# A change to a kernel

A Trainium2 kernel in Tile for eight cores. Each change is traced through the code before it is run; then its result is given, and at the end why.

## The inputs

From the reference program:

~~~python
D_MODEL = 1024
BATCH = 1
SEQ = 512
DEPTH = 2
A_HEADS = 4
A_HEAD_DIM = 256
A_WIDTH = A_HEADS * A_HEAD_DIM
A_CHUNK = 64
CONV_WIDTH = 4
B_GROUPS = 4
B_GROUP_DIM = 256
B_WIDTH = B_GROUPS * B_GROUP_DIM
POOL_WINDOWS = (2, 4, 8, 16)
C_HEADS = 16
C_HEAD_DIM = 64
C_WIDTH = C_HEADS * C_HEAD_DIM
KV_RANK = 256
IDX_HEADS = 4
IDX_DIM = 64
TOP_K_MAX = 256
Q_BLOCK = 128
NUM_BUCKETS = 32
MAX_DISTANCE = 128
EPS = 1e-6
N_EVEN = (DEPTH + 1) // 2
N_ODD = DEPTH // 2
EVEN_SPLITS = (A_WIDTH, A_WIDTH, A_WIDTH, A_WIDTH, A_WIDTH, 2 * A_HEADS, B_WIDTH, B_WIDTH)
EVEN_IN = sum(EVEN_SPLITS)
ODD_SPLITS = (C_WIDTH, KV_RANK, IDX_HEADS * IDX_DIM, IDX_DIM, IDX_HEADS, C_WIDTH)
ODD_IN = sum(ODD_SPLITS)
kernel_name = 'hybrid_mlstm_pool_dsa_gated'
_drawn_inputs = setup_float32
def setup_float32(seed: int = 0) -> dict:
    key = jax.random.key(0)
    ks = jax.random.split(key, 20)
    nrm = jax.random.normal
    f32 = jnp.float32
    b_i = 0.1 * nrm(ks[4], (N_EVEN, A_HEADS), f32)
    b_f = jnp.linspace(3.0, 6.0, A_HEADS, dtype=f32)[None] + 0.1 * nrm(ks[5], (N_EVEN, A_HEADS), f32)
    return {
        'x': nrm(ks[0], (BATCH, SEQ, D_MODEL), f32),
        'e_norm': 1.0 + 0.02 * nrm(ks[1], (N_EVEN, D_MODEL), f32),
        'e_w_in': nrm(ks[2], (N_EVEN, D_MODEL, EVEN_IN), f32) * D_MODEL ** -0.5,
        'e_conv': nrm(ks[3], (N_EVEN, CONV_WIDTH, 2 * A_WIDTH), f32) * CONV_WIDTH ** -0.5,
        'e_b_if': jnp.concatenate([b_i, b_f], axis=-1),
        'e_g_head': 1.0 + 0.02 * nrm(ks[6], (N_EVEN, A_HEADS, A_HEAD_DIM), f32),
        'e_w_pool': nrm(ks[7], (N_EVEN, B_GROUPS, B_GROUP_DIM, B_GROUP_DIM), f32) * B_GROUP_DIM ** -0.5,
        'e_s_pool': 1.0 + 0.02 * nrm(ks[8], (N_EVEN, B_WIDTH), f32),
        'e_w_out': nrm(ks[9], (N_EVEN, A_WIDTH + B_WIDTH, D_MODEL), f32) * (A_WIDTH + B_WIDTH) ** -0.5,
        'o_norm': 1.0 + 0.02 * nrm(ks[10], (N_ODD, D_MODEL), f32),
        'o_w_in': nrm(ks[11], (N_ODD, D_MODEL, ODD_IN), f32) * D_MODEL ** -0.5,
        'o_g_kv': 1.0 + 0.02 * nrm(ks[12], (N_ODD, KV_RANK), f32),
        'o_w_uk': nrm(ks[13], (N_ODD, KV_RANK, C_WIDTH), f32) * KV_RANK ** -0.5,
        'o_w_uv': nrm(ks[14], (N_ODD, KV_RANK, C_WIDTH), f32) * KV_RANK ** -0.5,
        'o_g_q': 1.0 + 0.02 * nrm(ks[15], (N_ODD, C_HEAD_DIM), f32),
        'o_g_k': 1.0 + 0.02 * nrm(ks[16], (N_ODD, C_HEAD_DIM), f32),
        'o_w_out': nrm(ks[17], (N_ODD, C_WIDTH, D_MODEL), f32) * C_WIDTH ** -0.5,
        'rel_bias': 0.5 * nrm(ks[18], (NUM_BUCKETS, C_HEADS), f32),
    }
def setup_float32(seed=0):
    import zlib
    import numpy as np
    out = dict(_drawn_inputs(seed))
    spreads = {}
    factors = {'e_norm': 2.727,
     'e_g_head': 5.667,
     'e_s_pool': 6.663,
     'o_norm': 5.295,
     'o_g_kv': 8.0,
     'o_g_q': 8.0,
     'o_g_k': 8.0}
    for name, (base, spread) in spreads.items():
        noise = np.random.default_rng([zlib.crc32(name.encode()), seed]).standard_normal(out[name].shape)
        drawn = base * np.exp(spread * noise) if base else spread * noise
        out[name] = __import__('jax').numpy.asarray(drawn.astype(out[name].dtype))
    for name, factor in factors.items():
        out[name] = (out[name] * factor).astype(out[name].dtype)
    return out
def setup_inputs():
    return {k: jnp.asarray(v).astype(jnp.bfloat16) for k, v in setup_float32(0).items()}
~~~

## The kernel

This version passes the check below. Parts that the changes do not touch are left out, as marked.

~~~python
import math
from contextlib import ExitStack
import ml_dtypes
import numpy as np
import concourse.bass as bass
from concourse import mybir
from concourse.libnrt import (
    TRN2_NUM_CORES_PER_NODE,
    PhysicalAddress,
    get_dma_mask_from_physical,
    logical_to_physical_core_id,
)
# ... lines 13 to 20 left out
BF = mybir.dt.bfloat16
FH = mybir.dt.float16
# ... lines 23 to 31 left out
def pair_exchange(tc, out, in_):
    with tc.collective(replica_groups=G, shared_outs=[out], sems=2) as cc:
        arrived, passed = cc.sems
        sig = cc.remote_sem_update_broadcast(passed).ins
        for arm in tc.SwitchCoreId([mybir.EngineType.Pool]):
            node = arm.node_id_4 & 1
            me = arm.pa.phys % NODE
# ... lines 39 to 43 left out
            mask = get_dma_mask_from_physical(me, peer)
            assert bin(mask).count("1") == 16
            pa = PhysicalAddress.from_phys(peer)
            cc.remote_dma_fused([
                bass.RemoteDMATransfer(
                    dma_engine_mask=mask,
                    srcs=[in_],
                    dsts=[bass.Dst(out, rid=pa.rid, pnc=pa.pnc, write_sem=arrived.sem)],
                    alu_op=bass.HOSTGEN_ALU_COPY,
# ... lines 53 to 56 left out
def _tables():
# ... lines 58 to 70 left out
    matb = np.ascontiguousarray(np.stack([rev, iia, iib, itop, blk], 1)).astype(bf)
# ... lines 72 to 92 left out
    return ident.astype(bf), matf, matb, onehot.astype(bf), pcore
def kernel(tc, ins, outs):
    nc = tc.nc
    V, A, P, T, SY = nc.vector, nc.scalar, nc.gpsimd, nc.tensor, nc.sync
    ds = bass.ds
# ... lines 98 to 104 left out
    ftab = nc.dram_tensor("ftab", [16, 1024], BF)
    vD = nc.dram_tensor("vD", [512, 1024], FH)
    pid = nc.sync.partition_id()
    ENG = {mybir.EngineType.PE, mybir.EngineType.Activation, mybir.EngineType.DVE}
    with ExitStack() as st:
        st.enter_context(tc.manual_schedule(engines=ENG))
        cp = st.enter_context(tc.sbuf_pool(name="cp", bufs=1))
        wout = cp.tile([128, 16, 1024], BF, name="wout")
        owin = cp.tile([128, 8, 2628], BF, name="owin")
        BT = cp.tile([128, 8, 512], BF, name="BT")
        identb = cp.tile([128, 128], BF, name="identb")
        identh = cp.tile([128, 128], FH, name="identh")
        matb = cp.tile([128, 5, 128], BF, name="matb")
        matf = cp.tile([128, 3, 128], F32, name="matf")
        onesf = cp.tile([128, 128], F32, name="onesf")
        onesb = cp.tile([128, 128], BF, name="onesb")
# ... lines 121 to 125 left out
        xown = cp.tile([128, 1024], BF, name="xown")
        acc = cp.tile([128, 512], F32, name="acc")
        ydA = cp.tile([128, 8, 130], BF, name="ydA")
        ydB = cp.tile([128, 8, 128], BF, name="ydB")
        identf, tri, iif = matf[:, 0, :], matf[:, 1, :], matf[:, 2, :]
        blk = matb[:, 4, :]
        pp = st.enter_context(tc.psum_pool(name="pp", bufs=1))
        turn_ = [0]
# ... lines 134 to 139 stand in the diff
            tj = s0.enter_context(tc.sbuf_pool(name="tj", bufs=2))
            def big():
                return tp.tile([128, 512], F32, tag="big", name="big")
            prow0 = lp.tile([8, 128], BF, name="prow0")
            prow = lp.tile([22, 128], BF, name="prow")
            xs = lp.tile([128, 4, 1024], BF, name="xs")
# ... lines 146 to 153 stand in the diff
            pdst = lp.tile([128, 4, 512], BF, name="pdst")
            usrc = lp.tile([128, 2, 512], BF, name="usrc")
            udst = lp.tile([128, 2, 512], BF, name="udst")
            ysA = lp.tile([128, 8, 130], BF, name="ysA")
            ysB = lp.tile([128, 8, 128], BF, name="ysB")
            warm = psrc[:, 0, :]
            V.memset(psrc[:, 0, :], 0.0)
            x3 = ins["x"][0].rearrange("(j p) d -> p j d", p=128)
            w3 = ins["e_w_in"][0].rearrange("(k p) n -> p k n", p=128)
            wo3 = ins["e_w_out"][0].rearrange("(k p) n -> p k n", p=128)
            ow3 = ins["o_w_in"][0].rearrange("(k p) n -> p k n", p=128)
            def wload(i, base):
                SY.dma_start(out=win[i][:], in_=w3[:, :, ds(base + pid * 128, 128)])
            def after(t, probe):
                P.tensor_copy(out=t, in_=probe)
            SY.dma_start(out=xs[:, 0, :], in_=x3[:, 0, :])
            SY.dma_start(out=identb[:], in_=d_ident[:, :])
# ... lines 171 to 177 stand in the diff
            SY.dma_start(out=prow[4:8, :], in_=ins["e_conv"][0][:, ds(1024 + pid * 128, 128)])
            P.memset(mhalf[:], -0.5)
            P.dma_start(out=bif[:], in_=ins["e_b_if"][0].partition_broadcast(128))
            P.dma_start(out=prow[8:9, :], in_=ins["e_g_head"].rearrange("a h d -> a (h d)"))
            P.dma_start(out=prow[9:10, :], in_=ins["e_s_pool"][:, :])
            P.dma_start(out=prow[10:18, :], in_=ins["o_norm"][0].rearrange("(k p) -> k p", p=128))
            P.dma_start(out=prow[20:22, :], in_=ins["o_g_kv"][0].rearrange("(k p) -> k p", p=128))
            for i in range(2):
                P.dma_start(out=prow[18:19, i * 64:(i + 1) * 64], in_=ins["o_g_q"][:, :])
# ... lines 187 to 199 stand in the diff
            SY.dma_start(out=wp_[:, 0, :], in_=wpl[ds((pid % 2) * 128, 128), :])
            SY.dma_start(out=wp_[:, 1, :], in_=wpl[ds(128 - (pid % 2) * 128, 128), :])
# ... lines 202 to 214 stand in the diff
                junk = tj.tile([128, 1024], BF, tag="junk", name="junk")
                A.activation(junk[:], xs[:, j, :], AF.Square, accum_out=ssx[:, j:j + 1])
            def vsquare(j):
                junk = tj.tile([128, 1024], BF, tag="junk", name="junk")
                V.tensor_tensor_reduce(out=junk[:], in0=xs[:, j, :], in1=xs[:, j, :], op0=ALU.mult, op1=ALU.add,
                                       scale=1.0, scalar=0.0, accum_out=ssx[:, j:j + 1])
# ... lines 221 to 223 left out
            pst = ps([128, 8], BF)
            T.transpose(pst[:], prow0[:], identb[0:8, 0:8])
            V.tensor_copy(out=prm0[:], in_=pst[:])
            def xT(k):
                pt = ps([128, 512], BF)
                for j in range(4):
                    T.transpose(pt[:, j * 128:(j + 1) * 128], xs[:, j, k * 128:(k + 1) * 128], identb[:])
                A.activation(xhi[:, k, :], pt[:], AF.Copy, scale=prm0[:, k:k + 1])
                V.scalar_tensor_tensor(out=xlo[:, k, :], in0=pt[:], scalar=prm0[:, k:k + 1], in1=xhi[:, k, :],
                                       op0=ALU.mult, op1=ALU.subtract)
            def projk(p, i, k):
                T.matmul(p[:], lhsT=win[i][:, k, :], rhs=xhi[:, k, :], start=(k == 0), stop=False)
                T.matmul(p[:], lhsT=win[i][:, k, :], rhs=xlo[:, k, :], start=False, stop=(k == 7))
            def proj(i):
                p = ps([128, 512])
# ... lines 239 to 253 stand in the diff
            gat8 = lp.tile([128, 4, 8], F32, name="gat8")
            gat = lp.tile([128, 4, 2], F32, name="gat")
            half = lp.tile([128, 2], F32, name="half")
# ... lines 257 to 259 left out
            ub = lp.tile([128, 520], F32, name="ub")
            sa = lp.tile([128, 520], F32, name="sa")
            sb = lp.tile([128, 520], F32, name="sb")
# ... lines 263 to 268 stand in the diff
            for k in range(4):
                xT(k)
                if k == 2:
# ... lines 272 to 297 stand in the diff
            V.tensor_reduce(out=gat[:], in_=gat8[:].rearrange("p j (a h) -> p j a h", a=2), axis=AX.X, op=ALU.add)
            fg = gat[:, :, 1]
            A.activation(ab[:], fg, AF.Abs)
            A.activation(ab[:], ab[:], AF.Exp, scale=-1.0)
            A.activation(ab[:], ab[:], AF.Ln, bias=1.0)
            def evac(p, cb, i):
                V.tensor_tensor(out=cb[:, 8:520], in0=p[:], in1=rsB[:], op=ALU.mult)
                c = big()
                A.activation(c[:], cb[:, 8:520], AF.Copy, scale=prm[:, 4 * i + 3:4 * i + 4])
# ... lines 307 to 310 left out
            def tanh(c):
                th = big()
                A.activation(th[:], c[:], AF.Tanh, scale=0.5)
                return th
            def silu_mul(c, th):
                s2 = big()
                V.scalar_tensor_tensor(out=s2[:], in0=th[:], scalar=1.0, in1=c[:], op0=ALU.add, op1=ALU.mult)
                return s2
            def silu_hi(s2, i):
                A.activation(psrc[:, 2 * i, :], s2[:], AF.Copy, scale=(1.0 if i == 0 else 1.0 / 64))
            def silu_lo(s2, i):
                V.scalar_tensor_tensor(out=psrc[:, 2 * i + 1, :], in0=s2[:], scalar=(1.0 if i == 0 else 1.0 / 64),
# ... lines 323 to 328 stand in the diff
            V.tensor_tensor(out=pre[:, 3:4], in0=pre[:, 2:3], in1=lf[:, 2:3], op=ALU.add)
            pk_ = ps([128, 512])
            for k in range(3):
                projk(pk_, 1, k)
            pB = ps([128, 4])
            T.matmul(pB[:], lhsT=tri, rhs=lf[:], start=True, stop=False)
            T.matmul(pB[:], lhsT=onesf[:], rhs=pre[:], start=False, stop=True)
# ... lines 336 to 349 stand in the diff
            for j in range(3):
                tap(ck, cbk, 1, j)
            tk = tanh(ck)
            silu_lo(s2q, 0)
            MB = lp.tile([128, 512], F32, name="MB")
            V.tensor_tensor_scan(out=MB[:], data0=pa[:], data1=mhalf[:, 0:1].to_broadcast([128, 512]), initial=0.0, op0=ALU.max, op1=ALU.max)
# ... lines 356 to 400 stand in the diff
            for gi, sh in enumerate((2, 4, 8)):
                V.scalar_tensor_tensor(out=nxt[:, 8:520], in0=cur[:, 8 - sh:520 - sh], scalar=pcore[:, gi:gi + 1],
                                       in1=cur[:, 8:520], op0=ALU.mult, op1=ALU.add)
                cur, nxt = nxt, cur
            pl_ = big()
            V.scalar_tensor_tensor(out=pl_[:], in0=cur[:, 8:520], scalar=pcore[:, 5:6], in1=ub[:, 8:520],
                                   op0=ALU.mult, op1=ALU.subtract)
            V.tensor_tensor(out=cur[:, 8:24], in0=cur[:, 8:24], in1=pcore[:, 6:22], op=ALU.mult)
            V.tensor_tensor(out=pl_[:, 0:16], in0=cur[:, 8:24], in1=ub[:, 8:24], op=ALU.subtract)
            A.copy(out=usrc[:, 0, :], in_=pl_[:])
            V.tensor_tensor(out=usrc[:, 1, :], in0=pl_[:], in1=usrc[:, 0, :], op=ALU.subtract)
            pair_exchange(tc, udst[:], usrc[:])
            after(wout[0:1, 0, 0:1], udst[0:1, 0, 0:1])
            SY.dma_start(out=wout[:, 0:8, :], in_=wo3[:, 0:8, :])
            V.tensor_tensor(out=mcol[:], in0=pM[:], in1=bcol[:], op=ALU.add)
            A.activation(em[:], mcol[:], AF.Exp, scale=-2.0)
            def gate(p, name):
                z = big()
                V.tensor_tensor(out=z[:], in0=p[:], in1=rsB[:], op=ALU.mult)
                th = big()
                A.activation(th[:], z[:], AF.Tanh, scale=0.5)
# ... lines 422 to 425 left out
            for j in range(4):
                w = 512 - 128 * j
                t0 = 128 * j
                p = ps([128, w])
                n = 0
                for src in (psrc, pdst):
                    for (ki, qi) in ((2, 0), (2, 1), (3, 0)):
                        T.matmul(p[:], lhsT=src[:, ki, t0:t0 + 128], rhs=src[:, qi, t0:512], start=(n == 0),
                                 stop=(n == 5))
                        n += 1
                wf = big()
                V.tensor_tensor(out=wf[:, 0:w], in0=p[:], in1=DT[j][:], op=ALU.mult)
                wh = lp.tile([128, w], BF, name="wh%d" % j)
                wl = lp.tile([128, w], BF, name="wl%d" % j)
                A.copy(out=wh[:], in_=wf[:, 0:w])
# ... lines 441 to 447 stand in the diff
            V.tensor_tensor(out=osc[:], in0=po[:], in1=rsB[:], op=ALU.mult)
            tho = lp.tile([128, 512], F32, name="tho")
            A.activation(tho[:], osc[:], AF.Tanh, scale=0.5)
            pY = ps([128, 512])
            n = 0
            for i, src in enumerate((usrc, udst)):
                for b in range(2):
                    T.matmul(pY[:], lhsT=wp_[:, i, :], rhs=src[:, b, :], start=(n == 0), stop=(n == 3))
                    n += 1
            yb = big()
            V.scalar_tensor_tensor(out=yb[:], in0=pY[:], scalar=half[:, 1:2], in1=szb[:], op0=ALU.mult, op1=ALU.mult)
            def put(y, dst):
                yv = y[:].rearrange("p (s f) -> p s f", s=8)
                A.copy(out=dst[:, :, 0:64], in_=yv)
                V.tensor_tensor(out=dst[:, :, 64:128], in0=yv, in1=dst[:, :, 0:64], op=ALU.subtract)
            put(yb, ysB)
            tile_mesh_alltoall_device(tc, ydB[:], ysB[:], replica_groups=G)
            after(owin[0:1, 0, 0:1], ydB[0:1, 0, 0:1])
            SY.dma_start(out=owin[:, :, 0:1024], in_=ow3[:, :, 0:1024])
            pza = proj(5)
            pQ = ps([128, 4])
            for i in range(4):
                for j in range(i + 1):
                    for wi_, ww in enumerate((WH, WL)):
                        T.matmul(pQ[:, i:i + 1], lhsT=ww[j][:, (i - j) * 128:(i - j + 1) * 128], rhs=onesb[:, 0:1],
                                 start=(j == 0 and wi_ == 0), stop=(j == i and wi_ == 1))
            pN = ps([128, 512])
            n = 0
            for j in range(4):
                for (vv, ww) in ((vhi, WH), (vlo, WH), (vhi, WL)):
# ... lines 478 to 484 left out
            sq = big()
            A.activation(sq[:], ho[:], AF.Square)
# ... lines 487 to 492 stand in the diff
            V.scalar_tensor_tensor(out=ysA[:, :, 128:130].bitcast(F32).rearrange("p (j a) o -> p j (a o)", a=2),
# ... lines 494 to 512 stand in the diff
            P.tensor_tensor(out=ctile[:], in0=ctile[:], in1=io[:], op=ALU.add)
        with ExitStack() as s1:
            lp = s1.enter_context(tc.sbuf_pool(name="mp", bufs=1))
            tp = s1.enter_context(tc.sbuf_pool(name="mt", bufs=2))
# ... lines 517 to 526 stand in the diff
            P.memset(qbd[:], 0.0)
            g2 = lp.tile([128, 1], F32, name="g2")
            P.tensor_tensor(out=g2[:], in0=prm[:, 18:19], in1=prm[:, 19:20], op=ALU.mult)
            P.tensor_scalar(out=g2[:], in0=g2[:], scalar1=0.125, scalar2=None, op0=ALU.mult)
            xf = lp.tile([128, 4, 2, 64], F32, name="xf")
            xn = lp.tile([128, 4, 2, 128], BF, name="xn")
            xnh = lp.tile([128, 4, 2, 64], FH, name="xnh")
            ss1 = lp.tile([128, 1], F32, name="ss1")
            rs1 = lp.tile([128, 1], F32, name="rs1")
            with ExitStack() as s2:
                pst = ps([128, 8])
                T.matmul(pst[:], lhsT=pcore[:, 30:158], rhs=ydA[:, :, 128:130].bitcast(F32).rearrange("p r o -> p (r o)"),
# ... lines 539 to 541 left out
                P.tensor_tensor(out=hsc[:], in0=hsc[:], in1=mhalf[:], op=ALU.pow)
                for h in range(4):
                    p = ps([128, 512])
                    for n in range(2):
                        for i in range(4):
                            r, b = 2 * h + i // 2, i % 2
                            T.matmul(p[n * 64:(n + 1) * 64, :], lhsT=ydA[:, r, b * 64:(b + 1) * 64],
# ... lines 549 to 554 stand in the diff
                for kk in range(4):
                    T.transpose(pts[kk // 2][:, kk % 2, :, :].rearrange("p a f -> p (a f)"),
                                acc[:, kk * 128:(kk + 1) * 128], identf)
                pss = ps([128, 1])
                T.matmul(pss[:], lhsT=iif, rhs=ss1[:], start=True, stop=True)
                for m in range(2):
                    sl = slice(2 * m, 2 * m + 2)
                    V.tensor_tensor(out=xf[:, sl, :, :], in0=pts[m][:],
                                    in1=prm[:, 10:18].rearrange("p (n k) -> p k n", n=2)[:, sl, :].unsqueeze(3).to_broadcast([128, 2, 2, 64]),
                                    op=ALU.mult)
                    A.copy(out=xn[:, sl, :, 0:64], in_=xf[:, sl, :, :])
                A.preload_act_table_set("natural_log_exp_and_others")
                V.tensor_scalar(out=rs1[:], in0=pss[:], scalar1=1.0 / 1024, scalar2=EPS, op0=ALU.mult, op1=ALU.add)
                P.tensor_tensor(out=rs1[:], in0=rs1[:], in1=mhalf[:, 0:1], op=ALU.pow)
# ... lines 569 to 574 stand in the diff
                             start=(k == 0), stop=(k == 7))
                pQI = ps([128, 256])
                def qi_k(k):
                    T.matmul(pQI[:], lhsT=xn[:, k // 2, k % 2, :], rhs=owin[:, (k % 2) * 4 + k // 2, 1280:1536],
# ... lines 579 to 582 left out
                V.tensor_scalar(out=kir[:], in0=pKI[:, 0:64].unsqueeze(1).to_broadcast([128, 2, 64]), scalar1=rs1[:],
                                scalar2=None, op0=ALU.mult)
                wir = lp.tile([128, 4], F32, name="wir")
                A.copy(out=wir[:], in_=pKI[:, 64:68])
                pk = ps([128, 64])
# ... lines 588 to 591 left out
                A.copy(out=qir[:], in_=pQI[:].rearrange("p (h f) -> p h f", h=4).unsqueeze(2).to_broadcast([128, 4, 2, 64]))
                kis_s = lp.tile([128, 128], BF, name="kis_s")
                V.tensor_copy(out=kis_s[:, 0:64], in_=pk[:])
# ... lines 595 to 602 stand in the diff
                             start=True, stop=True)
                pW = ps([128, 4])
                T.matmul(pW[:], lhsT=iif, rhs=wir[:], start=True, stop=True)
                qiT = lp.tile([128, 4, 64], BF, name="qiT")
                V.tensor_copy(out=qiT[:], in_=pq[:])
# ... lines 608 to 620 stand in the diff
                        for k in range(8):
                            T.matmul(p[:, i, :], lhsT=owin[:, k, base + i * 128:base + (i + 1) * 128], rhs=xnh[:, k % 4, k // 4, :],
                                     start=(k == 0), stop=(k == 7))
                    return p
                def rnorm(p, ones, m, width, name):
                    sq_ = tp.tile([128, m, 64], BF, tag="sq%d" % m, name="sq")
                    A.activation(sq_[:], p[:], AF.Square)
                    s = ps([128, 512 if m == 8 else 64])
# ... lines 629 to 632 left out
                            T.matmul(s[:], lhsT=ones, rhs=sq_[:, i, :], start=(i == 0), stop=(i == m - 1))
                    r = lp.tile([128, 512 if m == 8 else 64], F32, name=name)
# ... lines 635 to 641 stand in the diff
                    for hf in range(2):
                        for l in range(2):
                            T.matmul(p[hf * 64:(hf + 1) * 64, :], lhsT=qiT[:, h, :],
                                     rhs=kiG[:, hf * 4:hf * 4 + 4, l * 64:(l + 1) * 64], start=(l == 0), stop=(l == 1))
                    r = tp.tile([128, 256], F32, tag="ri", name="ri")
# ... lines 647 to 652 stand in the diff
                for i in range(2):
                    A.activation(ckf[:, i, :], pC[:, i, :], AF.Copy, scale=prm[:, 20 + i:21 + i])
                P.tensor_tensor(out=ckT[:], in0=ckf[:], in1=rc[:].unsqueeze(1).to_broadcast([128, 2, 64]), op=ALU.mult)
                pK = ps([128, 8, 64])
                for m in range(8):
                    for i in range(2):
                        T.matmul(pK[:, m, :], lhsT=wuk[:, i, m * 128:(m + 1) * 128], rhs=ckT[:, i, :], start=(i == 0),
                                 stop=(i == 1))
                kf = lp.tile([128, 8, 64], F32, name="kf")
                A.copy(out=kf[:], in_=pK[:])
                rk = rnorm(pK, blk, 8, 64, "rk")
                vsend = lp.tile([64, 1024], FH, name="vsend")
                for n in range(2):
                    p = ps([64, 512])
# ... lines 667 to 669 left out
                    A.copy(out=vsend[:, n * 512:(n + 1) * 512], in_=p[:])
                ksend = lp.tile([128, 512], FH, name="ksend")
                P.tensor_tensor(out=ksend[:], in0=kf[:].rearrange("p a f -> p (a f)"), in1=rk[:], op=ALU.mult)
                kG = lp.tile([128, 8, 512], FH, name="kG")
                with tc.collective(replica_groups=G, shared_outs=[kG[:], vD[:, :]], sems=2) as cc:
                    i2 = cc.remote_dma_broadcast_einops(vD[:, :], vsend[:], remote_sem=cc.sems[1], repeat="R p f -> S (R p) f")
                    i1 = cc.remote_dma_broadcast_einops(kG[:], ksend[:], remote_sem=cc.sems[0], repeat="R p f -> S p R f")
                    cc.wait_inc(cc.sems[1], i2, acquire=[vD[:, :]])
# ... lines 678 to 683 stand in the diff
                rq = rnorm(pQ, blk, 8, 64, "rq")
                rq3 = rq[:].rearrange("p (a f) -> p a f", a=8)
                for a in range(2):
                    h_ = slice(a * 64, a * 64 + 64)
                    P.tensor_tensor(out=qbd[h_, :, a * 64:a * 64 + 64], in0=qf[h_, :, :], in1=rq3[h_, :, :], op=ALU.mult)
                pZ = colproj(1604, 8)
                zt = lp.tile([128, 8, 64], F32, name="zt")
                zs = lp.tile([128, 8, 64], F32, name="zs")
                A.activation(zs[:], pZ[:], AF.Copy, scale=0.5)
                A.activation(zt[:], pZ[:], AF.Tanh, scale=0.5)
                szT = lp.tile([128, 8, 64], F32, name="szT")
                P.tensor_tensor(out=szT[:], in0=zt[:], in1=zs[:], op=ALU.mult)
                P.tensor_tensor(out=szT[:], in0=szT[:], in1=zs[:], op=ALU.add)
# ... lines 697 to 713 left out
                mb = lp.tile([128, 256], BF, name="mb")
                V.tensor_scalar(out=mb[:], in0=sc[:], scalar1=th[:], scalar2=-1e30, op0=ALU.is_lt, op1=ALU.mult)
# ... lines 716 to 725 stand in the diff
                T.matmul(LT[i][:, 0:256], lhsT=matb[:, 1, :], rhs=mb[:], start=False, stop=False)
                T.matmul(LT[i][:, 256:512], lhsT=matb[:, 2, :], rhs=mb[:], start=False, stop=True)
            NM, SM, PT, ST, PO = {}, {}, {}, {}, {}
            def rmax(i):
                NM[i] = tp.tile([128, 1], F32, tag="nm", bufs=4, name="nm")
                V.tensor_reduce(out=NM[i][:], in_=LT[i][:], axis=AX.X, op=ALU.max, negate=True)
            def expo(i):
                PE_[i] = tp.tile([128, 512], FH, tag="pe", bufs=3, name="pe")
                SM[i] = tp.tile([128, 1], F32, tag="sm", bufs=4, name="sm")
                A.activation(PE_[i][:], LT[i][:], AF.Exp, bias=NM[i][:], accum_out=SM[i][:])
            def diag(i):
                V.reciprocal(out=SM[i][:], in_=SM[i][:])
                DG[i] = tp.tile([128, 128], FH, tag="dg", bufs=3, name="dg")
                V.tensor_scalar(out=DG[i][:], in0=identh[:], scalar1=SM[i][:], scalar2=None, op0=ALU.mult)
            def turn(i):
                PT[i] = bank(5 + i % 2, [128, 4, 128])
                for j in range(4):
                    T.matmul(PT[i][:, j, :], lhsT=PE_[i][:, j * 128:(j + 1) * 128], rhs=DG[i][:], start=True, stop=True)
            def copy(i):
                ST[i] = tp.tile([128, 4, 128], FH, tag="sT", name="sT")
                A.copy(out=ST[i][:], in_=PT[i][:])
            def values(i):
                PO[i] = bank(7, [128, 128])
# ... lines 749 to 751 left out
            def gated(i):
                for a in range(2):
                    h_ = slice(a * 64, a * 64 + 64)
# ... lines 755 to 766 stand in the diff
            rmax(1)
            diag(0)
            for s in range(10):
# ... lines 770 to 773 left out
                if s < 8:
                    turn(s)
# ... lines 776 to 794 stand in the diff
                for n in range(2):
                    cc.wait_inc(cc.sems[n], inc[n], acquire=[fG[n][hs[n]]])
            for n in range(2):
                (SY if n else A).dma_start(
                    out=out[0].rearrange("(r t) d -> t r d", r=8)[:, :, n * 512:(n + 1) * 512],
                    in_=fG[n][hs[n]])
~~~

## The check

Each version is built for the chip and then run in the instruction-level simulator with its race detector on. The run must end, and the outputs must be finite and agree with the reference within bounds. A version can fail by a data race, a semaphore race, a deadlock, NaN or inf, wrong values, a read of memory that it has not written, or a refusal by the build. The simulator fills memory that was never written with NaN and refuses most reads of bytes that still belong to an earlier tile. Tile gives a tile its slot at its first write; tiles of one tag take their slots in the order in which the code first writes them, while other ready work may be reordered; a deadlock over slots is found when the kernel is built.

## Change 1, to the kernel above

~~~diff
--- before.py
+++ after.py
@@ -134,6 +134,10 @@
         def ps(shape, dt=F32):
             turn_[0] += 1
             return pp.tile(shape, dt, tag="b%d" % (turn_[0] % 8), name="ps")
+        def keep_warm(n, src):
+            p = ps([128, 512])
+            for _ in range(n):
+                T.matmul(p[:], lhsT=src[:, 0:128], rhs=src, start=True, stop=True)
         with ExitStack() as s0:
             lp = s0.enter_context(tc.sbuf_pool(name="lp", bufs=1))
             tp = s0.enter_context(tc.sbuf_pool(name="tp", bufs=6))
@@ -146,8 +150,7 @@
             xhi = lp.tile([128, 8, 512], BF, name="xhi")
             xlo = lp.tile([128, 8, 512], BF, name="xlo")
             win = [lp.tile([128, 8, 128], BF, name="win%d" % i) for i in range(6)]
-            wv = lp.tile([128, 8, 128], BF, name="wv")
-            wg = lp.tile([128, 8, 8], BF, name="wg")
+            wv = lp.tile([128, 8, 136], BF, name="wv")
             wp_ = lp.tile([128, 2, 128], BF, name="wp_")
             bif = lp.tile([128, 8], BF, name="bif")
             psrc = lp.tile([128, 4, 512], BF, name="psrc")
@@ -171,7 +174,8 @@
             for j in range(1, 4):
                 SY.dma_start(out=xs[:, j, :], in_=x3[:, j, :])
             SY.dma_start(out=prow0[:], in_=ins["e_norm"][0].rearrange("(k p) -> k p", p=128))
-            SY.dma_start(out=wg[:], in_=w3[:, :, 5120:5128])
+            SY.dma_start(out=wv[:, :, 128:136], in_=w3[:, :, 5120:5128])
+            SY.dma_start(out=wv[:, :, 0:128], in_=w3[:, :, ds(2048 + pid * 128, 128)])
             wload(0, 0)
             SY.dma_start(out=matf[:], in_=d_matf[:, :, :])
             SY.dma_start(out=prow[0:4, :], in_=ins["e_conv"][0][:, ds(pid * 128, 128)])
@@ -187,13 +191,12 @@
                 P.dma_start(out=prow[19:20, i * 64:(i + 1) * 64], in_=ins["o_g_k"][:, :])
             SY.dma_start(out=pcore[:], in_=d_pcore[ds(pid, 1), :, :].rearrange("a p f -> (a p) f"))
             wload(1, 1024)
-            SY.dma_start(out=wv[:], in_=w3[:, :, ds(2048 + pid * 128, 128)])
             wload(2, 5128)
+            wload(3, 6152)
             oh = lp.tile([32, 1024], BF, name="oh")
             rb = lp.tile([32, 16], BF, name="rb")
             SY.dma_start(out=oh[:], in_=d_onehot[:, :])
             SY.dma_start(out=rb[:], in_=ins["rel_bias"][:, :])
-            wload(3, 6152)
             SY.dma_start(out=matb[:], in_=d_matb[:, :, :])
             wload(4, 3072)
             wpl = ins["e_w_pool"][0].rearrange("g c d -> (g c) d")
@@ -202,13 +205,12 @@
             wload(5, 4096)
             SY.dma_start(out=xown[0:64, :], in_=ins["x"][0][ds(pid * 64, 64), :])
             SY.dma_start(out=wout[:, 8:16, :], in_=wo3[:, 8:16, :])
+            SY.dma_start(out=owin[:, :, 1024:1604], in_=ow3[:, :, 1024:1604])
             V.memset(onesf[:], 1.0)
             V.memset(onesb[:], 1.0)
             P.memset(xown[64:128, :], 0.0)
             A.preload_act_table_set("natural_log_exp_and_others")
-            pwarm = ps([128, 512])
-            for i in range(10):
-                T.matmul(pwarm[:], lhsT=warm[:, 0:128], rhs=warm, start=True, stop=True)
+            keep_warm(10, warm)
             ssx = lp.tile([128, 4], F32, name="ssx")
             rst = lp.tile([128, 4], F32, name="rst")
             def square(j):
@@ -239,15 +241,16 @@
                 for k in range(8):
                     projk(p, i, k)
                 return p
-            def bcast_diag(col):
-                dg = big()
-                P.tensor_tensor(out=dg[:].rearrange("p (j f) -> p j f", j=4),
-                                in0=identf.unsqueeze(1).to_broadcast([128, 4, 128]),
-                                in1=col.unsqueeze(2).to_broadcast([128, 4, 128]), op=ALU.mult)
-                return dg
-            def bcast_mm(dg):
+            def diag_of(eng, col, row):
+                dg = row.rearrange("p (j f) -> p j f", j=4)
+                eng.tensor_tensor(out=dg, in0=identb[:].unsqueeze(1).to_broadcast([128, 4, 128]),
+                                  in1=col.unsqueeze(2).to_broadcast([128, 4, 128]), op=ALU.mult)
+                return row
+            def bcast_mm(dgs):
                 pb = ps([128, 512])
-                T.matmul(pb[:], lhsT=onesf[:], rhs=dg[:], start=True, stop=True)
+                for i, dg in enumerate(dgs):
+                    T.matmul(pb[:], lhsT=onesb[:], rhs=dg, start=(i == 0),
+                             stop=(i == len(dgs) - 1))
                 return pb
             vhi = lp.tile([128, 4, 128], BF, name="vhi")
             vlo = lp.tile([128, 4, 128], BF, name="vlo")
@@ -263,6 +266,9 @@
             c4 = lambda n: lp.tile([128, 4], F32, name=n)
             ab, lf, pre, bcol, acol, mcol, em, den = (
                 c4(n) for n in ("ab", "lf", "pre", "bcol", "acol", "mcol", "em", "den"))
+            rsh = lp.tile([128, 4], BF, name="rsh")
+            rsl = lp.tile([128, 4], BF, name="rsl")
+            ach = lp.tile([128, 4], BF, name="ach")
             P.memset(pre[:, 0:1], 0.0)
             for b in (cbq, cbk, ub, sa, sb):
                 P.memset(b[:, 0:8], 0.0)
@@ -272,26 +278,31 @@
                     square(3)
                     P.tensor_scalar(out=ssx[:], in0=ssx[:], scalar1=1.0 / 1024, scalar2=EPS, op0=ALU.mult, op1=ALU.add)
                     P.tensor_tensor(out=rst[:], in0=ssx[:], in1=mhalf[:], op=ALU.pow)
-                    dg = bcast_diag(rst[:])
-            pg = ps([128, 4, 8])
+                    P.tensor_copy(out=rsh[:], in_=rst[:])
+                    P.tensor_tensor(out=rsl[:], in0=rst[:], in1=rsh[:], op=ALU.subtract)
+                    dgs = [diag_of(P, rsh[:], usrc[:, 0, :]), diag_of(P, rsl[:], usrc[:, 1, :])]
+            pv = [ps([128, 2, 136]) for _ in range(2)]
             pq = ps([128, 512])
             for k in range(8):
                 if k + 4 < 8:
                     xT(k + 4)
                 for j in range(4):
-                    T.matmul(pg[:, j, :], lhsT=xhi[:, k, j * 128:(j + 1) * 128], rhs=wg[:, k, :],
-                             start=(k == 0 and j == 0), stop=False)
-                    T.matmul(pg[:, j, :], lhsT=xlo[:, k, j * 128:(j + 1) * 128], rhs=wg[:, k, :],
-                             start=False, stop=(k == 7 and j == 3))
+                    T.matmul(pv[j // 2][:, j % 2, :], lhsT=xhi[:, k, j * 128:(j + 1) * 128], rhs=wv[:, k, :],
+                             start=(k == 0 and j % 2 == 0), stop=False)
+                    T.matmul(pv[j // 2][:, j % 2, :], lhsT=xlo[:, k, j * 128:(j + 1) * 128], rhs=wv[:, k, :],
+                             start=False, stop=(k == 7 and j % 2 == 1))
                 projk(pq, 0, k)
                 if k == 5:
                     pst = ps([128, 22], BF)
                     T.transpose(pst[:], prow[:, :], identb[0:22, 0:22])
                     A.copy(out=prm[:], in_=pst[:])
                 if k == 6:
-                    prb = bcast_mm(dg)
+                    turn_[0] += 3
+                    prb = bcast_mm(dgs)
                     A.copy(out=rsB[:], in_=prb[:])
-            V.tensor_tensor(out=gat8[:], in0=pg[:], in1=rst[:].unsqueeze(2).to_broadcast([128, 4, 8]), op=ALU.mult)
+            for jj in range(2):
+                V.tensor_tensor(out=gat8[:, 2 * jj:2 * jj + 2, :], in0=pv[jj][:, :, 128:136],
+                                in1=rst[:, 2 * jj:2 * jj + 2].unsqueeze(2).to_broadcast([128, 2, 8]), op=ALU.mult)
             V.tensor_tensor(out=gat8[:], in0=gat8[:], in1=bif[:].unsqueeze(1).to_broadcast([128, 4, 8]), op=ALU.add)
             V.tensor_tensor(out=gat8[:], in0=gat8[:], in1=pcore[:, 22:30].unsqueeze(1).to_broadcast([128, 4, 8]),
                             op=ALU.mult)
@@ -323,6 +334,8 @@
                                        in1=psrc[:, 2 * i, :], op0=ALU.mult, op1=ALU.subtract)
             cq = evac(pq, cbq, 0)
             A.preload_act_table_set("exp_and_others")
+            for j in range(4):
+                A.activation(vhi[:, j, :], pv[j // 2][:, j % 2, 0:128], AF.Copy, scale=rst[:, j:j + 1])
             V.scalar_tensor_tensor(out=lf[:], in0=fg, scalar=0.0, in1=ab[:], op0=ALU.min, op1=ALU.subtract)
             V.tensor_copy(out=pre[:, 1:2], in_=lf[:, 0:1])
             V.tensor_tensor(out=pre[:, 2:3], in0=lf[:, 0:1], in1=lf[:, 1:2], op=ALU.add)
@@ -336,14 +349,18 @@
             tap(cq, cbq, 0, 0)
             V.tensor_copy(out=bcol[:], in_=pB[:])
             V.tensor_tensor(out=acol[:], in0=gat[:, :, 0], in1=bcol[:], op=ALU.subtract)
-            dga = bcast_diag(acol[:])
+            V.tensor_copy(out=ach[:], in_=acol[:])
+            dga = diag_of(V, ach[:], psrc[:, 3, :])
             tap(cq, cbq, 0, 1)
             tap(cq, cbq, 0, 2)
             tq = tanh(cq)
             for k in range(3, 8):
                 projk(pk_, 1, k)
+            for j in range(4):
+                V.scalar_tensor_tensor(out=vlo[:, j, :], in0=pv[j // 2][:, j % 2, 0:128], scalar=rst[:, j:j + 1],
+                                       in1=vhi[:, j, :], op0=ALU.mult, op1=ALU.subtract)
             V.tensor_scalar(out=half[:], in0=prm[:, 8:10], scalar1=0.5, scalar2=None, op0=ALU.mult)
-            pa = bcast_mm(dga)
+            pa = bcast_mm([dga])
             ck = evac(pk_, cbk, 1)
             s2q = silu_mul(cq, tq)
             silu_hi(s2q, 0)
@@ -356,45 +373,23 @@
             s2k = silu_mul(ck, tk)
             silu_hi(s2k, 1)
             silu_lo(s2k, 1)
-            pv = ps([128, 4, 128])
-            for k in range(8):
-                for j in range(4):
-                    T.matmul(pv[:, j, :], lhsT=xhi[:, k, j * 128:(j + 1) * 128], rhs=wv[:, k, :],
-                             start=(k == 0 and j == 0), stop=False)
-                    T.matmul(pv[:, j, :], lhsT=xlo[:, k, j * 128:(j + 1) * 128], rhs=wv[:, k, :],
-                             start=False, stop=(k == 7 and j == 3))
             DT = [lp.tile([128, 512 - 128 * j], F32, name="DT%d" % j) for j in range(4)]
             dd = big()[:].rearrange("p (j f) -> p j f", j=4)
             for j in range(4):
                 P.tensor_scalar(out=dd[:, j, :], in0=MB[:, j * 128:(j + 1) * 128], scalar1=acol[:, j:j + 1],
-                                scalar2=0.0, op0=ALU.subtract, op1=ALU.max)
+                                scalar2=-80.0, op0=ALU.subtract, op1=ALU.max)
             P.affine_select(out=dd, in_=dd, pattern=[[0, 4], [1, 128]], compare_op=ALU.is_ge, fill=1e4, base=0,
                             channel_multiplier=-1)
             for j in range(3):
                 A.activation(DT[j][:, 128:], MB[:, (j + 1) * 128:512], AF.Exp, scale=-1.0, bias=acol[:, j:j + 1])
             for j in range(4):
-                A.activation(vhi[:, j, :], pv[:, j, :], AF.Copy, scale=rst[:, j:j + 1])
-            for j in range(4):
-                V.scalar_tensor_tensor(out=vlo[:, j, :], in0=pv[:, j, :], scalar=rst[:, j:j + 1],
-                                       in1=vhi[:, j, :], op0=ALU.mult, op1=ALU.subtract)
-            for j in range(4):
                 A.activation(DT[j][:, 0:128], dd[:, j, :], AF.Exp, scale=-1.0)
             pair_exchange(tc, pdst[:], psrc[:])
             pu = proj(2)
-            fsb = lp.tile([16, 1024], BF, name="fsb")
-            for n in range(2):
-                pf = ps([16, 512])
-                T.matmul(pf[:], lhsT=rb[:], rhs=oh[:, n * 512:(n + 1) * 512], start=True, stop=True)
-                A.copy(out=fsb[:, n * 512:(n + 1) * 512], in_=pf[:])
-            P.dma_start(out=ftab[:, :], in_=fsb[:])
             pM = ps([128, 4])
             for j in range(4):
                 T.matmul(pM[:, j:j + 1], lhsT=MB[:, j * 128:(j + 1) * 128], rhs=identf[:, 0:1], start=True, stop=True)
-            after(owin[0:1, 0, 1024:1025], pdst[0:1, 0, 0:1])
-            SY.dma_start(out=owin[:, :, 1024:1604], in_=ow3[:, :, 1024:1604])
-            for hh in range(2):
-                src = bass.AP(ftab, hh * 1024 + 448 - 64 * pid, [[1, 64], [2048, 8], [1, 512]])
-                SY.dma_start(out=BT[hh * 64:(hh + 1) * 64, :, :], in_=src)
+            pzb = proj(3)
             V.tensor_tensor(out=ub[:, 8:520], in0=pu[:], in1=rsB[:], op=ALU.mult)
             V.tensor_tensor(out=sa[:, 8:520], in0=ub[:, 8:520], in1=ub[:, 7:519], op=ALU.add)
             cur, nxt = sa, sb
@@ -441,7 +436,6 @@
                 V.tensor_tensor(out=wl[:], in0=wf[:, 0:w], in1=wh[:], op=ALU.subtract)
                 WH.append(wh)
                 WL.append(wl)
-            pzb = proj(3)
             szb = gate(pzb, "szb")
             po = proj(4)
             osc = big()
@@ -487,6 +481,23 @@
             ya = big()
             V.scalar_tensor_tensor(out=ya[:], in0=ho[:], scalar=half[:, 0:1], in1=sza[:], op0=ALU.mult, op1=ALU.mult)
             put(ya, ysA)
+            fsb = lp.tile([16, 1024], BF, name="fsb")
+            for n in range(2):
+                pf = ps([16, 512])
+                T.matmul(pf[:], lhsT=rb[:], rhs=oh[:, n * 512:(n + 1) * 512], start=True, stop=True)
+                A.copy(out=fsb[:, n * 512:(n + 1) * 512], in_=pf[:])
+            pb = ps([128, 512])
+            for n in range(2):
+                hs = slice(n * 64, (n + 1) * 64)
+                cs = slice(n * 512, (n + 1) * 512)
+                T.matmul(pb[hs, :], lhsT=matb[:, 3, 0:64], rhs=xown[:, cs], start=True, stop=False)
+            def outb(rs):
+                for r in rs:
+                    for b in range(2):
+                        for n in range(2):
+                            T.matmul(pb[n * 64:(n + 1) * 64, :], lhsT=ydB[:, r, b * 64:(b + 1) * 64],
+                                     rhs=wout[:, 8 + r, n * 512:(n + 1) * 512], start=False, stop=(r == 7 and b == 1))
+            outb(range(3))
             pR = ps([128, 4])
             for j in range(4):
                 T.matmul(pR[:, j:j + 1], lhsT=sq[:, j * 128:(j + 1) * 128], rhs=onesf[:, 0:1], start=True, stop=True)
@@ -494,19 +505,12 @@
                                    in0=den[:].unsqueeze(2).to_broadcast([128, 4, 2]), scalar=4 * EPS * 128,
                                    in1=pR[:].unsqueeze(2).to_broadcast([128, 4, 2]), op0=ALU.mult, op1=ALU.add)
             tile_mesh_alltoall_device(tc, ydA[:].bitcast(mybir.dt.uint16), ysA[:].bitcast(mybir.dt.uint16), replica_groups=G)
-            pb = ps([128, 512])
-            for n in range(2):
-                hs = slice(n * 64, (n + 1) * 64)
-                cs = slice(n * 512, (n + 1) * 512)
-                T.matmul(pb[hs, :], lhsT=matb[:, 3, 0:64], rhs=xown[:, cs], start=True, stop=False)
-            for r in range(8):
-                for b in range(2):
-                    for n in range(2):
-                        T.matmul(pb[n * 64:(n + 1) * 64, :], lhsT=ydB[:, r, b * 64:(b + 1) * 64],
-                                 rhs=wout[:, 8 + r, n * 512:(n + 1) * 512], start=False, stop=(r == 7 and b == 1))
+            outb(range(3, 8))
+            P.dma_start(out=ftab[:, :], in_=fsb[:])
             A.copy(out=acc[:], in_=pb[:])
             P.tensor_copy(out=identh[:], in_=identb[:])
             io = lp.tile([128, 256], F32, name="io")
+            after(io[0:1, 0:1], ydB[0:1, 0, 0:1])
             P.iota(io[:], pattern=[[1, 256]], base=0, channel_multiplier=0, allow_small_or_imprecise_dtypes=True)
             P.tensor_scalar(out=ctile[:], in0=io[:], scalar1=pcore[:, 3:4], scalar2=-1e30, op0=ALU.is_gt, op1=ALU.mult)
             P.tensor_scalar(out=io[:], in0=io[:], scalar1=-1e-30, scalar2=pcore[:, 4:5], op0=ALU.mult, op1=ALU.add)
@@ -517,10 +521,12 @@
             wuk = lp.tile([128, 2, 1024], BF, name="wuk")
             wuv = lp.tile([128, 2, 1024], BF, name="wuv")
             wo = lp.tile([128, 8, 1024], BF, name="wo")
-            after(owin[0:1, 0, 1604:1605], ydA[0:1, 0, 0:1])
+            after(wuk[0:1, 0, 0:1], ydA[0:1, 0, 0:1])
             SY.dma_start(out=wuk[:], in_=ins["o_w_uk"][0].rearrange("(k p) n -> p k n", p=128))
             SY.dma_start(out=wuv[:], in_=ins["o_w_uv"][0].rearrange("(k p) n -> p k n", p=128))
-            SY.dma_start(out=owin[:, :, 1604:2628], in_=ow3[:, :, 1604:2628])
+            for hh in range(2):
+                src = bass.AP(ftab, hh * 1024 + 448 - 64 * pid, [[1, 64], [2048, 8], [1, 512]])
+                SY.dma_start(out=BT[hh * 64:(hh + 1) * 64, :, :], in_=src)
             epsc = lp.tile([128, 1], F32, name="epsc")
             V.memset(epsc[:], EPS)
             qbd = lp.tile([128, 8, 128], FH, name="qbd")
@@ -549,6 +555,7 @@
                                      rhs=wout[:, r, n * 512:(n + 1) * 512], start=(i == 0), stop=(i == 3))
                     V.scalar_tensor_tensor(out=acc[:], in0=p[:], scalar=hsc[:, h:h + 1], in1=acc[:],
                                            op0=ALU.mult, op1=ALU.add)
+                keep_warm(2, wout[:, 0, 0:512])
                 junk = tp.tile([128, 512], F32, tag="junk", name="junk")
                 A.activation(junk[:], acc[:], AF.Square, accum_out=ss1[:])
                 pts = [ps([128, 2, 2, 64]) for _ in range(2)]
@@ -569,6 +576,7 @@
                 for m in range(2):
                     sl = slice(2 * m, 2 * m + 2)
                     V.tensor_tensor(out=xn[:, sl, :, 64:128], in0=xf[:, sl, :, :], in1=xn[:, sl, :, 0:64], op=ALU.subtract)
+                keep_warm(4, wout[:, 0, 0:512])
                 pKI = ps([128, 68])
                 for k in range(8):
                     T.matmul(pKI[:], lhsT=xn[:, k // 2, k % 2, :], rhs=owin[:, (k % 2) * 4 + k // 2, 1536:1604],
@@ -595,8 +603,8 @@
                 V.tensor_tensor(out=kis_s[:, 64:128], in0=pk[:], in1=kis_s[:, 0:64], op=ALU.subtract)
                 kiG = lp.tile([128, 8, 128], BF, name="kiG")
                 tile_mesh_allgather_device(tc, kiG[:], kis_s[:], "R p f -> S p R f", replica_groups=G)
-                after(wo[0:1, 0, 0:1], kiG[0:1, 0, 0:1])
-                SY.dma_start(out=wo[:], in_=ins["o_w_out"][0].rearrange("(k p) n -> p k n", p=128))
+                after(owin[0:1, 0, 1604:1605], kiG[0:1, 0, 0:1])
+                SY.dma_start(out=owin[:, :, 1604:2628], in_=ow3[:, :, 1604:2628])
                 pq = ps([128, 4, 64])
                 for h in range(4):
                     T.matmul(pq[:, h, :], lhsT=qir[:, h, :, :].rearrange("p a f -> p (a f)"), rhs=iif[:, 0:64],
@@ -608,13 +616,6 @@
                 V.tensor_tensor(out=qiT[64:128, :, :], in0=pq[64:128, :, :], in1=qiT[64:128, :, :], op=ALU.subtract)
                 wid = lp.tile([128, 4], F32, name="wid")
                 V.tensor_copy(out=wid[:], in_=pW[:])
-                dgr = lp.tile([64, 64], F32, name="dgr")
-                V.tensor_scalar(out=dgr[:], in0=identf[0:64, 0:64], scalar1=rs1[0:64, :], scalar2=None, op0=ALU.mult)
-                pR = ps([128, 64])
-                T.matmul(pR[:], lhsT=onesf[0:64, :], rhs=dgr[:], start=True, stop=True)
-                for n in range(2):
-                    V.tensor_tensor(out=xnh[:, :, n, :], in0=xf[:, :, n, :],
-                                    in1=pR[:].unsqueeze(1).to_broadcast([128, 4, 64]), op=ALU.mult)
                 def colproj(base, m):
                     p = ps([128, m, 64])
                     for i in range(m):
@@ -635,7 +636,7 @@
                     A.activation(r[:], s[:], AF.Ln, scale=1.0 / width, bias=epsc[:])
                     A.activation(r[:], r[:], AF.Exp, scale=-0.5)
                     return r
-                pC = colproj(1024, 2)
+                keep_warm(4, wout[:, 0, 0:512])
                 sc = lp.tile([128, 256], F32, name="sc")
                 for h in range(4):
                     p = ps([128, 256])
@@ -647,6 +648,14 @@
                     A.activation(r[:], p[:], AF.Relu)
                     V.scalar_tensor_tensor(out=sc[:], in0=r[:], scalar=wid[:, h:h + 1],
                                            in1=(ctile[:] if h == 0 else sc[:]), op0=ALU.mult, op1=ALU.add)
+                dgr = lp.tile([64, 64], F32, name="dgr")
+                V.tensor_scalar(out=dgr[:], in0=identf[0:64, 0:64], scalar1=rs1[0:64, :], scalar2=None, op0=ALU.mult)
+                pR = ps([128, 64])
+                T.matmul(pR[:], lhsT=onesf[0:64, :], rhs=dgr[:], start=True, stop=True)
+                for n in range(2):
+                    V.tensor_tensor(out=xnh[:, :, n, :], in0=xf[:, :, n, :],
+                                    in1=pR[:].unsqueeze(1).to_broadcast([128, 4, 64]), op=ALU.mult)
+                pC = colproj(1024, 2)
                 rc = rnorm(pC, onesb[:], 2, 256, "rc")
                 ckT = lp.tile([128, 2, 64], FH, name="ckT")
                 ckf = lp.tile([128, 2, 64], F32, name="ckf")
@@ -678,6 +687,8 @@
                     cc.wait_inc(cc.sems[0], i1, acquire=[kG[:]])
                 vS = lp.tile([128, 4, 1024], FH, name="vS")
                 SY.dma_start(out=vS[:], in_=vD[:, :].rearrange("(j p) f -> p j f", p=128))
+                after(wo[0:1, 0, 0:1], kG[0:1, 0, 0:1])
+                SY.dma_start(out=wo[:], in_=ins["o_w_out"][0].rearrange("(k p) n -> p k n", p=128))
                 pQ = colproj(0, 8)
                 qf = lp.tile([128, 8, 64], F32, name="qf")
                 A.activation(qf[:], pQ[:], AF.Copy, scale=g2[:])
@@ -716,10 +727,10 @@
             base = turn_[0] + 1
             bank = lambda i, shape: pp.tile(shape, F32, tag="b%d" % ((base + i) % 8), name="pa")
             oz = lp.tile([128, 8, 64], BF, name="oz")
-            pF = bank(0, [128, 512])
+            pF = [bank(0, [128, 512]), bank(4, [128, 512])]
             LT, PE_, DG = {}, {}, {}
             def logits(i):
-                LT[i] = bank(1 + i % 4, [128, 512])
+                LT[i] = bank(1 + i % 3, [128, 512])
                 T.matmul(LT[i][:], lhsT=qbd[:, i, :], rhs=kG[:, :, i * 64:(i + 1) * 64], start=True, stop=False)
                 T.matmul(LT[i][:], lhsT=matb[:, 0, :], rhs=BT[:, i, :], start=False, stop=False)
             def mask(i):
@@ -755,12 +766,15 @@
                     V.tensor_tensor(out=oz[h_, i, :], in0=PO[i][h_, h_], in1=szT[h_, i, :], op=ALU.mult)
             def project(i):
                 for n in range(2):
-                    T.matmul(pF[n * 64:(n + 1) * 64, :], lhsT=oz[:, i, :], rhs=wo[:, i, n * 512:(n + 1) * 512],
+                    T.matmul(pF[n][n * 64:(n + 1) * 64, :], lhsT=oz[:, i, :], rhs=wo[:, i, n * 512:(n + 1) * 512],
                              start=False, stop=(i == 7))
-            T.matmul(pF[:], lhsT=identf, rhs=acc[:], start=True, stop=False)
-            for i in range(4):
+            for n in range(2):
+                T.matmul(pF[n][n * 64:(n + 1) * 64, :], lhsT=identf[:, n * 64:(n + 1) * 64], rhs=acc[:], start=True, stop=False)
+            for i in range(3):
                 logits(i)
-            for i in range(4):
+            for i in range(8):
+                T.matmul(bank(5, [128, 512])[:], lhsT=identb[:], rhs=wout[:, 0, 0:512], start=True, stop=True)
+            for i in range(3):
                 mask(i)
             rmax(0)
             expo(0)
@@ -776,19 +790,19 @@
                     copy(s)
                 if s + 1 < 8:
                     diag(s + 1)
+                if s + 3 < 8:
+                    logits(s + 3)
+                    mask(s + 3)
                 if 1 <= s < 9:
                     values(s - 1)
                     gated(s - 1)
                 if 2 <= s:
                     project(s - 2)
-                if s + 4 < 8:
-                    logits(s + 4)
-                    mask(s + 4)
             fin = [lp.tile([128, 512], BF, name="fin%d" % n) for n in range(2)]
             fG = [lp.tile([128, 8, 512], BF, name="fG%d" % n) for n in range(2)]
             hs = [slice(n * 64, (n + 1) * 64) for n in range(2)]
-            A.copy(out=fin[0][hs[0], :], in_=pF[hs[0], :])
-            V.tensor_copy(out=fin[1][hs[1], :], in_=pF[hs[1], :])
+            A.copy(out=fin[0][hs[0], :], in_=pF[0][hs[0], :])
+            V.tensor_copy(out=fin[1][hs[1], :], in_=pF[1][hs[1], :])
             with tc.collective(replica_groups=G, shared_outs=[fG[0][hs[0]], fG[1][hs[1]]], sems=2) as cc:
                 inc = [cc.remote_dma_broadcast_einops(fG[n][hs[n]], fin[n][hs[n]], remote_sem=cc.sems[n],
                                                       repeat="R p f -> S p R f") for n in range(2)]
~~~

### Trace

1. Hunks in the diff's order.
- `keep_warm` added: one `ps` bank and n matmuls.
- `wg` goes and `wv` widens to 136 columns, loaded by two DMAs; `wload(3)` and `owin[:, :, 1024:1604]` move earlier.
- `bcast_diag` becomes `diag_of`, writing bf16 rows into `usrc[:, 0..1, :]` and `psrc[:, 3, :]`. New tiles are `rsh`, `rsl`, `ach`.
- `pg` and the late `pv` become two early banks `pv[0..1]`; `turn_[0] += 3`.
- The `vhi`/`vlo` writes move up, the clamp becomes -80, and `proj(3)` moves up.
- `fsb`, the `ftab` store and the `BT` load move later. `pb` is split by `outb(range(3))` and `outb(range(3, 8))`.
- `after` targets change for `io`, `wuk`, `owin`, `wo`.
- `dgr`, `pR`, `xnh`, `pC` move behind the score loop; warm matmuls are added.
- `pF` becomes two banks, `LT` rotates over three, and `logits(s + 3)` precedes `values`.

2. Does every read of the new `wv` have a writer? `wv[:, :, 128:136]` comes from columns 5120:5128 and `wv[:, :, 0:128]` from `ds(2048 + pid * 128, 128)`. Together they cover all 136 columns for all 8 k, and the old `wg` and `wv` used the same sources.

3. Is the `pv` accumulation sound? One tile is 2*136*4 = 1088 bytes, inside a 2048-byte bank.
- At k=0, j=0, `start=(k == 0 and j % 2 == 0)` clears the bits of pv[0]'s bank. The j=0 xlo matmul adds. At j=1 start is False on columns 136..271 whose bits are clear, so it overwrites; its xlo matmul then adds.
- j=2 starts pv[1] likewise. At k=3 all add; at k=7, j=1 and j=3 stop.
The Trainium skill's PSUM page says a first_mm clears the whole bank's bits and that a clear bit means overwrite. Only one start falls in each bank, so no partial sum is lost.

4. Do the rotating tags put a live tile under a new one? Count `turn_`: warm 1, pst 2, xT(0..3) 3 to 6, pv 7 and 8 (b7, b0), pq 9 (b1), xT(4..7) 10 to 13 (b2 to b5), prow's pst 14 (b6).
At k=6, without the jump `prb` would take 15 = b7, which is pv[0], still accumulating. `turn_[0] += 3` makes it 18 = b2, whose xT(4) tile has been read.
Then pk_ 19 b3, pB 20 b4, pa 21 b5, pu 22 b6, pM 23 b7, pzb 24 b0. The last pv reads are in the `vlo` loop, written before `pa`, so pM and pzb come after them. pq's reader `evac(pq, cbq, 0)` precedes 25 = b1. No cycle here.

5. Continue. The j loop takes 25 to 28 (b1 to b4): pq, prb, pk_ and pB have all been read by then. po 29 b5 (pa was read by the scan), pY 30 b6 (pu read into `ub`), pza 31 b7 (pM read into `mcol`), pQ 32 b0 (`gate(pzb, "szb")` is earlier), pN 33 b1. Lines 478 to 484 are unseen and could shift the number. With no shift, pf takes b2 and b3, pb b4, pR b5. pb ends at `A.copy(out=acc[:], in_=pb[:])` before the next pool's first bank, so any shift leaves it safe.

6. Does PE wait for ever at `outb(range(3))`? It needs `ydB`, whose exchange was issued after `put(yb, ysB)`; that uses pY and szb, both earlier on PE. The `ydA` exchange needs pR, which follows on PE, but `ydB` needs nothing from it. Every core runs the same order, so the wait ends. Between the two `outb` calls pR writes another bank, and pb has one start for each partition half, so the sum survives.

7. Are the reused rows safe? `diag_of(P, ..., usrc[:, 0, :])` is read by `bcast_mm(dgs)` at k=6; `A.copy(out=usrc[:, 0, :]...)` comes far later. `psrc[:, 3, :]` is read by `bcast_mm([dga])` and only then rewritten by `silu_lo(s2k, 1)`. The warm matmuls read `psrc[:, 0, :]`, another row. Tile tracks these accesses and orders each rewrite after its read. `rearrange("p (j f) -> p j f", j=4)` on 512 columns gives 4 by 128, matching the broadcasts. Both Pool calls have SBUF operands only.

8. Does bf16 spoil the values? rst is sent as `rsh` plus `rsl`, about 16 bits, and each column sums single nonzero products, so rsB is good. `ach` is the suspicious one: bf16 acol has an error near 0.3 at magnitude 128. It feeds only `pa`, then `MB`. The same MB enters `DT` (with the fp32 `acol` as bias), `pM`, `mcol` and `em`. A shift of MB scales the weights and the exp(-m) floor together, so it cancels in the ratio; `den` multiplies EPS the same way, subject to its unseen lines.

9. MB can now fall below acol. The old clamp at 0 would have broken the scaling of the diagonal blocks; `scalar2=-80.0` leaves them alone. Entries below the diagonal of each `dd` block are at least -80 and are then replaced by `fill=1e4`, so exp gives 0. No inf arises.

10. Moved loads. `ftab` is stored after `outb(range(3, 8))` and read by the `BT` DMA in the next pool. The highest element is 1024+448+63+7*2048+511 = 16382, below 16384, at pid 0. BT is first read in `logits`. `owin` 1604:2628 is loaded after kiG and first read by `colproj(1604, 8)`; `colproj(1024, 2)` and `pQI` use 1024:1604, loaded early. `wo` is loaded after kG and first read by `project`. Each `after` writes one element that its DMA or iota then overwrites in full.

11. Score section: `dgr`, `xnh` and pC now follow the `sc` loop, which reads kiG, qiT, wid, ctile only. `xnh` is written before `pC = colproj(1024, 2)`, its first reader. The `keep_warm` operands `wout[:, 0, 0:512]` are loaded by the `wo3[:, 0:8, :]` DMA.

12. Final loop. Banks 0 and 4 hold pF, 1 to 3 LT, 5 and 6 PT, 7 PO: eight distinct tags. `logits(3)` at s=0 takes LT[0]'s bank; `rmax(0)` and `expo(0)` are already written. At s=3, `logits(6)` takes LT[3]'s bank; at s=4, `logits(7)` takes LT[4]'s. Lines 770 to 773 are unseen, presumably holding the remaining expo and rmax calls. LT[s] must be read before `turn(s)`, which consumes `PE_[s]`, so reuse follows its readers. LT[s+2] exists at the start of trip s, since trip s-1 wrote it. The eight warm matmuls into bank 5 have no reader and precede `turn(0)` on PE.

13. `pF[n]` starts on partitions n*64 to n*64+63 with `identf[:, n * 64:(n + 1) * 64]`, which selects acc's matching rows. `project` adds to that half only, and the two copies read just those halves, from two banks, so ScalarE and VectorE no longer share one.

14. Space: `wg` (128 bytes) goes, `wv` gains 128, and three 8-byte tiles are added. The growth is tiny; the total cannot be formed.

15. Weighing: no fault was followed to its end. The riskiest new access is the long-lived `pv` pair under the rotating tags, closed by `turn_[0] += 3`; next is the bf16 MB, closed by its common use and the -80 clamp. Doubt remains in the unseen lines. The forecast is a pass.

Verdict before the run: it passes the check (chance of passing: 83 in 100).

### Result

The version passed the check.

## Why change 1 passed

A near version deadlocked:

~~~text
concourse.bass_interp.DeadlockException: Deadlock detected!
Tile ps_384 (needed by I-385, InstMatmult from kernel.py::252) is waiting for a slot of tag 'b7' of pool 'pp' (bufs=1); all of that tag's slots are held by ps_280.
If the tiles on a line above must be live at the same time, raise bufs= for their tag or give some of them another tag.
Core 0, ins I-386, InstMatmult from kernel.py::252 deadlocked waiting for instruction I-385, InstMatmult from kernel.py::252 to start in instruction I-386
Core 0, ins I-387, InstTensorCopy from kernel.py::301 deadlocked waiting for instruction I-386, InstMatmult from kernel.py::252 to complete in instruction I-387
[cut]
~~~

From that version to this one:

~~~diff
--- before.py
+++ after.py
@@ -298,4 +298,5 @@
                     A.copy(out=prm[:], in_=pst[:])
                 if k == 6:
+                    turn_[0] += 3
                     prb = bcast_mm(dgs)
                     A.copy(out=rsB[:], in_=prb[:])
@@ -334,4 +335,6 @@
             cq = evac(pq, cbq, 0)
             A.preload_act_table_set("exp_and_others")
+            for j in range(4):
+                A.activation(vhi[:, j, :], pv[j // 2][:, j % 2, 0:128], AF.Copy, scale=rst[:, j:j + 1])
             V.scalar_tensor_tensor(out=lf[:], in0=fg, scalar=0.0, in1=ab[:], op0=ALU.min, op1=ALU.subtract)
             V.tensor_copy(out=pre[:, 1:2], in_=lf[:, 0:1])
@@ -354,4 +357,7 @@
             for k in range(3, 8):
                 projk(pk_, 1, k)
+            for j in range(4):
+                V.scalar_tensor_tensor(out=vlo[:, j, :], in0=pv[j // 2][:, j % 2, 0:128], scalar=rst[:, j:j + 1],
+                                       in1=vhi[:, j, :], op0=ALU.mult, op1=ALU.subtract)
             V.tensor_scalar(out=half[:], in0=prm[:, 8:10], scalar1=0.5, scalar2=None, op0=ALU.mult)
             pa = bcast_mm([dga])
@@ -377,9 +383,4 @@
             for j in range(3):
                 A.activation(DT[j][:, 128:], MB[:, (j + 1) * 128:512], AF.Exp, scale=-1.0, bias=acol[:, j:j + 1])
-            for j in range(4):
-                A.activation(vhi[:, j, :], pv[j // 2][:, j % 2, 0:128], AF.Copy, scale=rst[:, j:j + 1])
-            for j in range(4):
-                V.scalar_tensor_tensor(out=vlo[:, j, :], in0=pv[j // 2][:, j % 2, 0:128], scalar=rst[:, j:j + 1],
-                                       in1=vhi[:, j, :], op0=ALU.mult, op1=ALU.subtract)
             for j in range(4):
                 A.activation(DT[j][:, 0:128], dd[:, j, :], AF.Exp, scale=-1.0)
~~~

The easiest place to break is the bank under `prb`. `ps` hands out "b%d" % (turn_[0] % 8) with one slot per tag. By the printed calls, `pv` takes turns 7 and 8 (b7, b0), `pq` takes 9 (b1), the four later `xT` calls take 10 to 13, and the `prow` transpose takes 14 (b6). The next turn, 15, is b7 again, while `pv[0]` still lacks its k = 7 matmuls and every read.

`turn_[0] += 3` moves `prb` to turn 18, b2, the bank of `xT(4)`, which has already been read.

The near version lacks that line and shows the cost: ps_384 waits for "a slot of tag 'b7'", held by ps_280. I-385 and I-386 come from one source line, which fits the two matmuls of `bcast_mm(dgs)`, and I-387 is the copy after them. The message does not name ps_280, but every `ps` call from `pv` to `prb` is printed and `prb` stands eight turns after `pv[0]`, so the earlier tile on its tag is `pv[0]`. The moved `vhi` and `vlo` loops do not account for the change, since both versions write them after `prb` and after the k = 7 matmuls.

PE is under `manual_schedule`, so the k = 7 matmuls that finish `pv[0]` stand behind the blocked `prb` matmul in the order written. The slot cannot be freed. The one-slot rule comes from the message ("bufs=1") and the code. Tile found this while building, so the near version gives no program to run. This pass says nothing about the chip.

The trace in hindsight. Step 4 decided it: it put `prb` on 15 = b7 without the jump and on 18 = b2 with it, and the near version's message names b7. Step 4 counted past left-out lines before the first `pst` without saying so; the b7 in the message supports that count. Steps 5, 8 and 12 also lean on left-out lines, step 12 with "presumably"; the pass settles those doubts for this build and these inputs, the bf16 `ach` and the -80 clamp of steps 8 and 9 included.

To carry over. When an accumulator from a rotating one-slot tag is made to live longer, number every tile call until its last matmul and read, and check that no call written in between lands on its tag.
